# A change to a kernel

A Trainium2 kernel in Tile for eight cores. Each change is traced through the code before it is run; then its result is given, and at the end why.

## The inputs

From the reference program:

~~~python
D_MODEL = 1024
BATCH = 1
SEQ = 2048
DEPTH = 1
SB_HEAD_DIM = 64
SB_WIDTH = D_MODEL // 2
SB_HEADS = SB_WIDTH // SB_HEAD_DIM
GLA_HEADS = 4
GLA_WIDTH = D_MODEL - SB_WIDTH
GLA_DV = GLA_WIDTH // GLA_HEADS
GLA_DK = GLA_DV // 2
GLA_KEY_WIDTH = GLA_HEADS * GLA_DK
GLA_GATE_RANK = 16
GLA_GATE_NORMALIZER = 16.0
GLA_CHUNK = 64
Q_BLOCK = 128
D_FF = 2816
CONV_WIDTH = 3
EPS = 1e-6
IN_SPLITS = (SB_WIDTH, SB_WIDTH, SB_WIDTH,
             GLA_KEY_WIDTH, GLA_KEY_WIDTH, GLA_WIDTH,
             GLA_GATE_RANK, GLA_WIDTH)
IN_COLS = sum(IN_SPLITS)
kernel_name = "hybrid_stickbreak_gla_convffn"
_drawn_inputs = setup_float32
def setup_float32(seed: int = 0) -> dict:
    key = jax.random.key(0)
    ks = jax.random.split(key, 16)
    nrm = lambda k, shape, s: jax.random.normal(k, shape, dtype=jnp.float32) * s
    gain = lambda k, shape: 1.0 + 0.02 * jax.random.normal(k, shape, dtype=jnp.float32)
    return {
        "x": nrm(ks[0], (BATCH, SEQ, D_MODEL), 1.0),
        "attn_norm_g": gain(ks[1], (DEPTH, D_MODEL)),
        "w_in": nrm(ks[2], (DEPTH, D_MODEL, IN_COLS), D_MODEL ** -0.5),
        "w_gate_up": nrm(ks[3], (DEPTH, GLA_GATE_RANK, GLA_KEY_WIDTH), GLA_GATE_RANK ** -0.5),
        "b_gate_up": nrm(ks[4], (DEPTH, GLA_KEY_WIDTH), 0.1),
        "sb_out_g": gain(ks[5], (DEPTH, SB_WIDTH)),
        "gla_out_g": gain(ks[6], (DEPTH, GLA_WIDTH)),
        "w_out": nrm(ks[7], (DEPTH, D_MODEL, D_MODEL), D_MODEL ** -0.5),
        "ffn_norm_g": gain(ks[8], (DEPTH, D_MODEL)),
        "w_ffn_up": nrm(ks[9], (DEPTH, D_MODEL, 2 * D_FF), D_MODEL ** -0.5),
        "conv_w": nrm(ks[10], (DEPTH, CONV_WIDTH, 2 * D_FF), CONV_WIDTH ** -0.5),
        "conv_b": nrm(ks[11], (DEPTH, 2 * D_FF), 0.01),
        "w_ffn_down": nrm(ks[12], (DEPTH, D_FF, D_MODEL), D_FF ** -0.5),
        "final_norm_g": gain(ks[13], (D_MODEL,)),
    }
def setup_float32(seed=0):
    import zlib
    import numpy as np
    out = dict(_drawn_inputs(seed))
    spreads = {}
    factors = {'b_gate_up': 3.629,
     'sb_out_g': 4.625,
     'gla_out_g': 7.774,
     'ffn_norm_g': 4.874,
     'conv_b': 8.0,
     'final_norm_g': 2.743}
    for name, (base, spread) in spreads.items():
        noise = np.random.default_rng([zlib.crc32(name.encode()), seed]).standard_normal(out[name].shape)
        drawn = base * np.exp(spread * noise) if base else spread * noise
        out[name] = __import__('jax').numpy.asarray(drawn.astype(out[name].dtype))
    for name, factor in factors.items():
        out[name] = (out[name] * factor).astype(out[name].dtype)
    return out
def setup_inputs():
    return {k: jnp.asarray(v).astype(jnp.bfloat16) for k, v in setup_float32(0).items()}
~~~

## The kernel

This version passes the check below. Parts that the changes do not touch are left out, as marked.

~~~python
import numpy as np
import ml_dtypes
import concourse.bass as bass
from concourse import mybir
F32 = mybir.dt.float32
BF16 = mybir.dt.bfloat16
F16 = mybir.dt.float16
ALU = mybir.AluOpType
ACT = mybir.ActivationFunctionType
S = 2048
D = 1024
FF = 2816
# ... lines 13 to 16 left out
ECLAMP = 1e19
TW = 264
# ... lines 19 to 21 left out
def _consts(nc):
    ident = np.eye(128, dtype=np.float32)
    u = np.arange(128)[:, None]
    s = np.arange(128)[None, :]
    strict = (u < s).astype(np.float32)
    gla = ((u <= s) & (u // 64 == s // 64)).astype(np.float32)
    lo = np.zeros((128, 128), np.float32)
    lo[:64, :] = 1.0
    ones = np.ones((128, 128), np.float32)
    gla4 = np.tile(gla, (1, 4))
    scan = np.tile((np.arange(512) % 64 != 0).astype(np.float32)[None, :], (128, 1))
    cb = np.concatenate([ident, strict, lo, ones, gla4, scan], 1).astype(ml_dtypes.bfloat16)
    tri = (u >= s).astype(np.float32)
    ch = np.concatenate([tri, ones], 1).astype(np.float16)
    sel = np.zeros((8, 22, 8), np.float32)
    for r in range(8):
        for j in range(2):
            if r > 0:
                sel[r, 2 * r + j, j] = 1.0
            for c in range(1, 4):
                sel[r, 14 + 2 * c + j, 2 * c + j] = 1.0
    sel = sel.astype(ml_dtypes.bfloat16)
    return (
        nc.inline_tensor(cb, name="cst_bf"),
        nc.inline_tensor(ch, name="cst_h"),
        nc.inline_tensor(sel, name="cst_sel"),
    )
def kernel(tc, ins, outs):
    nc = tc.nc
    x = ins["x"]
    out = outs[0]
    pid = nc.partition_id()
    hh = pid // 2
    cb_d, ch_d, sel_d = _consts(nc)
    pers = tc.alloc_tile_pool(name="pers", bufs=1)
    p2 = tc.alloc_tile_pool(name="p2", bufs=1)
    p1 = tc.alloc_tile_pool(name="p1", bufs=1, side="right")
    ps = tc.alloc_tile_pool(name="ps", bufs=1, space=bass.MemoryType.PSUM)
    nc.scalar.preload_act_table_set("natural_log_exp_and_others")
    cb = pers.tile([128, 1536], BF16, name="cb")
    xn = pers.tile([128, 2, D], BF16, name="xn")
    def xload(c, eng):
        eng.dma_start(
            out=xn[(c % 2) * 64:(c % 2) * 64 + 64, c // 2, :],
            in_=x[0, bass.ds(pid * 64 + c * 512, 64), :],
        )
    stg0 = p1.tile([8, 128], BF16, name="stg0")
    xload(0, nc.sync)
    xload(1, nc.scalar)
    nc.sync.dma_start(out=cb[:, 0:128], in_=cb_d[:, 0:128])
    nc.scalar.dma_start(out=stg0[:], in_=ins["attn_norm_g"][0, :].rearrange("(r p) -> r p", p=128))
    xload(2, nc.sync)
    xload(3, nc.scalar)
    ident = cb[:, 0:128]
    m_strict = cb[:, 128:256]
    ones_lo = cb[:, 256:384]
    ones_b = cb[:, 384:512]
    m_gla4 = cb[:, 512:1024]
    m_scan = cb[:, 1024:1536]
    ch = pers.tile([128, 256], F16, name="ch")
    tri_h = ch[:, 0:128]
    ones_h = ch[:, 128:256]
    w1 = p1.tile([128, 8, 512], BF16, name="w1")
    wlr = p1.tile([128, 8, 16], BF16, name="wlr")
    wg = p1.tile([16, 64], BF16, name="wg")
    w_in = ins["w_in"]
    def wcol(dst, off, n, eng):
        eng.dma_start(out=dst, in_=w_in[0, :, bass.ds(off, n)].rearrange("(k p) c -> p k c", p=128))
    wcol(w1[:, :, 0:64], pid * 64, 64, nc.sync)
    wcol(w1[:, :, 64:128], pid * 64 + 512, 64, nc.sync)
    wcol(w1[:, :, 384:448], pid * 64 + 1024, 64, nc.sync)
    wcol(w1[:, :, 448:512], pid * 64 + 2048, 64, nc.sync)
    nc.sync.dma_start(out=wlr[:], in_=w_in[0, :, 2560:2576].rearrange("(k p) c -> p k c", p=128))
    nc.sync.dma_start(out=wg[:], in_=ins["w_gate_up"][0, :, bass.ds(hh * 64, 64)])
    wcol(w1[:, :, 320:384], pid * 64 + 2576, 64, nc.sync)
    wcol(w1[:, :, 128:192], hh * 64 + 1536, 64, nc.sync)
    wcol(w1[:, :, 192:256], hh * 64 + 1792, 64, nc.sync)
    nc.sync.dma_start(out=ch[:], in_=ch_d[:, :])
    nc.sync.dma_start(out=cb[:, 128:1536], in_=cb_d[:, 128:1536])
    bgb = pers.tile([128, 1], BF16, name="bgb")
    gout = pers.tile([128, 1], BF16, name="gout")
    nc.sync.dma_start(out=bgb[0:64, :], in_=ins["b_gate_up"][0, bass.ds(hh * 64, 64)].rearrange("(p o) -> p o", o=1))
    nc.sync.dma_start(out=gout[0:64, :], in_=ins["sb_out_g"][0, bass.ds(pid * 64, 64)].rearrange("(p o) -> p o", o=1))
# ... lines 105 to 114 stand in the diff
    for t in range(2):
        sq = p1.tile([128, D], BF16, name="sqx", tag="sqx", bufs=1)
        ssq = p1.tile([128, 1], F32, name="ssqx", tag="ssqx", bufs=2)
        nc.scalar.activation(sq[:], xn[:, t, :], ACT.Square, accum_out=ssq[:])
        rs = p1.tile([128, 1], F32, name="rsx", tag="rsx", bufs=2)
        nc.scalar.activation(rs[:], ssq[:], ACT.Ln, scale=1.0 / D, bias=epst[:])
        nc.scalar.activation(rs[:], rs[:], ACT.Exp, scale=-0.5)
        if t == 0:
            pt = psum([128, 8], BF16, "mm", 2)
            nc.tensor.transpose(pt[:], stg0[:], ident[0:8, 0:8])
            nc.vector.tensor_copy(g1[:], pt[:])
        xs = p1.tile([128, D], BF16, name="xs", tag="xs", bufs=2)
        nc.vector.tensor_scalar(xs[:], xn[:, t, :], rs[:], None, ALU.mult)
        pT = psum([128, 8, 128], BF16, "z", 2)
        for k in range(8):
            nc.tensor.transpose(pT[:, k, :], xs[:, k * 128:(k + 1) * 128], ident)
        for c2 in range(2):
            nc.vector.tensor_tensor(
                hown[:, 2 * t + c2, :, :].rearrange("p t k -> p k t"),
                pT[:, :, c2 * 64:c2 * 64 + 64],
                g1[:].unsqueeze(2).to_broadcast([128, 8, 64]),
                ALU.mult,
            )
    def bcast(pairs, **kw):
        with tc.collective(replica_groups=GROUPS, shared_outs=[d for d, _ in pairs], sems=len(pairs)) as cc:
            incs = [
                cc.remote_dma_broadcast_einops(d, sr, remote_sem=sm, **kw)
                for (d, sr), sm in zip(pairs, cc.sems)
            ]
            for (d, _), sm, inc in zip(pairs, cc.sems, incs):
                cc.wait_inc(sm, inc, acquire=[d])
    bcast(
        [
            (hT[:, c].rearrange("p r t k -> p r (t k)"), hown[:, c].rearrange("p t k -> p (t k)"))
            for c in range(4)
        ],
        repeat="R p f -> S p R f",
    )
    bgf = pers.tile([128, 1], F32, name="bgf")
    nc.vector.tensor_scalar(bgf[0:64, :], bgb[0:64, :], -1.0, None, ALU.mult)
    nc.vector.memset(bgf[64:128, :], 0.0)
# ... lines 156 to 161 stand in the diff
    Pv = p2.tile([64, 32, 2, 64], BF16, name="Pv")
    dec = p2.tile([64, 32], F32, name="dec")
# ... lines 164 to 170 stand in the diff
    nc.gpsimd.memset(kn2[0:64, :, 1, :], 0.0)
    rcv_g = pers.tile([128, 8, TW], BF16, name="rcv_g")
    oT = pers.tile([128, 8, TW], BF16, name="oT")
# ... lines 174 to 180 stand in the diff
    def up_load(dst, i0, n, k, eng):
        return eng.dma_start(
            out=dst[:, k, :, :],
            in_=w_up[0, k * 128:(k + 1) * 128, :].rearrange("p (h c) -> p h c", h=2)[:, :, i0 * 128:(i0 + n) * 128],
        )
    gate_inst = None
    late = []
    stgA = p2.tile([88, 128], BF16, name="stgA")
    stgB = p2.tile([96, 128], BF16, name="stgB")
    nc.sync.dma_start(out=stgA[:], in_=ins["conv_w"][0, 0:2, :].rearrange("t (r p) -> (t r) p", p=128))
    nc.sync.dma_start(out=stgB[0:44, :], in_=ins["conv_w"][0, 2, :].rearrange("(r p) -> r p", p=128))
    nc.sync.dma_start(out=stgB[44:88, :], in_=ins["conv_b"][0, :].rearrange("(r p) -> r p", p=128))
    nc.sync.dma_start(out=stgB[88:96, :], in_=ins["ffn_norm_g"][0, :].rearrange("(r p) -> r p", p=128))
    cw = pers.tile([128, 184], F32, name="cw")
    xh = pers.tile([22, D], BF16, name="xh")
    nc.vector.memset(xh[0:2, :], 0.0)
    for r in range(1, 8):
        nc.scalar.dma_start(out=xh[2 * r:2 * r + 2, :], in_=x[0, r * 64 - 2:r * 64, :])
    for c in range(1, 4):
        nc.scalar.dma_start(out=xh[14 + 2 * c:16 + 2 * c, :], in_=x[0, bass.ds(pid * 64 + (c * 512 - 2), 2), :])
# ... lines 201 to 234 stand in the diff
                c = c0
# ... lines 236 to 371 stand in the diff
            for a in range(2):
                n = 8 * c + 2 * t + a
# ... lines 374 to 469 stand in the diff
        p3 = tc.alloc_tile_pool(name="p3", bufs=1, side="right")
        wuB = p3.tile([128, 8, 2, (NI - NA) * 128], BF16, name="wuB")
# ... lines 472 to 502 stand in the diff
            mybir.DependencyInfo(mybir.DependencyClass.Sync, mybir.DependencyReason.DATA), reason="late weights",
        )
    exchange([3], False)
    p2.release()
    p4 = tc.alloc_tile_pool(name="p4", bufs=1)
    actT = p4.tile([128, NI, 256], BF16, name="actT")
    early = p4.tile([128, NE, 2, 192], BF16, name="early")
    def ffn_up(i, c0, n, tags, hold=False):
        nt = n * 66
        cols = slice(c0 * 66, c0 * 66 + nt)
        wt, ii = (wuA, i) if i < NA else (wuB, i - NA)
        res = []
        for hx in range(2):
            f = hx * NI + i
            p = psum([128, 512], F32, tags[(2 * i + hx) % len(tags)], 2)
            for k in range(8):
                nc.tensor.matmul(
                    p[:, 0:nt], wt[:, k, hx, ii * 128:(ii + 1) * 128], x1g[:, k, cols], start=(k == 0), stop=(k == 7)
                )
            pv = p[:, 0:nt].rearrange("p (c t) -> p c t", t=66)
            cv = p4.tile([128, 4, 64], F32, name="cv", tag="cv", bufs=3)
            nc.scalar.activation(
                cv[:, 0:n, :], pv[:, :, 2:66], ACT.Identity, bias=cw[:, 132 + f:133 + f], scale=cw[:, 88 + f:89 + f]
            )
            nc.vector.scalar_tensor_tensor(
                cv[:, 0:n, :], pv[:, :, 1:65], cw[:, 44 + f:45 + f], cv[:, 0:n, :], ALU.mult, ALU.add
            )
            if hold:
                c2 = early[:, i, hx, :].rearrange("p (c t) -> p c t", t=64)
            elif hx == 0:
                c2 = p4.tile([128, 4, 64], F32, name="c2", tag="c2", bufs=2)
            else:
                c2 = p4.tile([128, 4, 64], BF16, name="c3", tag="c3", bufs=3)
            nc.vector.scalar_tensor_tensor(
                c2[:, 0:n, :], pv[:, :, 0:64], cw[:, f:f + 1], cv[:, 0:n, :], ALU.mult, ALU.add
            )
            res.append(c2)
        if hold:
            return
        sl = p4.tile([128, 4, 64], BF16, name="sl", tag="sl", bufs=3)
        nc.scalar.activation(sl[:, 0:n, :], res[0][:, 0:n, :], ACT.Silu)
        nc.vector.tensor_tensor(
# ... lines 545 to 553 stand in the diff
    x1c = p4.tile([128, 8, 256], BF16, name="x1c")
    for m in range(8):
        nc.gpsimd.tensor_copy(
            x1c[:, m, :].rearrange("p (c t) -> p c t", t=64),
            x1[:, m, :].rearrange("p (c t) -> p c t", t=66)[:, :, 2:66],
        )
    wd = p4.tile([128, NI, D], BF16, name="wd")
    for q in range(2):
        nc.sync.dma_start(
            out=wd[:, q * 11:(q + 1) * 11, :],
            in_=ins["w_ffn_down"][0, q * 1408:(q + 1) * 1408, :].rearrange("(i p) d -> p i d", p=128),
        )
# ... lines 566 to 574 stand in the diff
    nhalf = p4.tile([128, 1], F32, name="nhalf")
    nc.vector.memset(nhalf[:], -0.5)
    for t in range(2):
        sqj = p4.tile([128, 512], BF16, name="sqj", tag="sqj", bufs=1)
        s2 = p4.tile([128, 2], F32, name="s2", tag="s2", bufs=2)
        pp = []
        for n2 in range(2):
            p = psum([128, 512], F32, "z" if n2 == 0 else "L", 2)
            pp.append(p)
            for m in range(4):
                nc.tensor.matmul(
                    p[:, m * 128:(m + 1) * 128],
                    x1c[:, 4 * n2 + m, t * 128:(t + 1) * 128],
                    ident,
                    start=(m == 0), stop=False, skip_group_check=True,
                )
            for i in range(NI):
                nc.tensor.matmul(
                    p[:], actT[:, i, t * 128:(t + 1) * 128], wd[:, i, n2 * 512:(n2 + 1) * 512],
                    start=False, stop=(i == NI - 1), skip_group_check=True,
                )
            nc.scalar.activation(sqj[:], p[:], ACT.Square, accum_out=s2[:, n2:n2 + 1])
        rr = p4.tile([128, 1], F32, name="rr", tag="rr", bufs=2)
        nc.vector.tensor_tensor(rr[:], s2[:, 0:1], s2[:, 1:2], ALU.add)
        nc.vector.tensor_scalar(rr[:], rr[:], 1.0 / D, EPS, ALU.mult, ALU.add)
        nc.gpsimd.tensor_tensor(rr[:], rr[:], nhalf[:], ALU.pow)
        for n2 in range(2):
            nc.vector.scalar_tensor_tensor(
                yb[:, t, n2 * 512:(n2 + 1) * 512], pp[n2][:], rr[:], gfin[:, n2 * 512:(n2 + 1) * 512], ALU.mult, ALU.mult
            )
        every = p5.tile([128, 8, D], BF16, name="every", tag="every", bufs=2)
        bcast([(every[:], yb[:, t, :])], repeat="R p f -> S p R f")
        for c2 in range(2):
            (nc.sync if c2 == 0 else nc.scalar).dma_start(
                out=out[0, :, :].rearrange("(c r t) d -> c t r d", r=8, t=64)[2 * t + c2],
                in_=every[c2 * 64:(c2 + 1) * 64, :, :],
            )
    ps.release()
    p4.release()
    p5.release()
    pers.release()
~~~

## The check

Each version is built for the chip and then run in the instruction-level simulator with its race detector on. The run must end, and the outputs must be finite and agree with the reference within bounds. A version can fail by a data race, a semaphore race, a deadlock, NaN or inf, wrong values, a read of memory that it has not written, or a refusal by the build. The simulator fills memory that was never written with NaN and refuses most reads of bytes that still belong to an earlier tile. Tile gives a tile its slot at its first write; tiles of one tag take their slots in the order in which the code first writes them, while other ready work may be reordered; a deadlock over slots is found when the kernel is built.

## Change 1, to the kernel above

~~~diff
--- before.py
+++ after.py
@@ -105,10 +105,11 @@
     nc.sync.dma_start(out=gout[64:128, :], in_=ins["gla_out_g"][0, bass.ds(pid * 64, 64)].rearrange("(p o) -> p o", o=1))
     epst = pers.tile([128, 1], F32, name="epst")
     nc.vector.memset(epst[:], EPS)
-    wm = p1.tile([128, 512], BF16, name="wm")
+    wm = p1.tile([128, 256], BF16, name="wm")
     nc.vector.memset(wm[:], 0.5)
+    banks = {"mm": 1, "my": 1, "g": 1, "O": 1, "z": 2, "L": 2}
     def psum(shape, dt, tag, bufs):
-        return ps.tile(shape, dt, name=tag, tag=tag, bufs=bufs)
+        return ps.tile(shape, dt, name=tag, tag=tag, bufs=banks[tag])
     hT = p1.tile([128, 4, 8, 64, 8], BF16, name="hT")
     hown = p1.tile([128, 4, 64, 8], BF16, name="hown")
     g1 = p1.tile([128, 8], F32, name="g1")
@@ -156,6 +157,10 @@
     goutf = pers.tile([128, 1], F32, name="goutf")
     nc.vector.tensor_copy(goutf[0:64, :], gout[0:64, :])
     nc.vector.tensor_scalar(goutf[64:128, :], gout[64:128, :], -1.0, None, ALU.mult)
+    wmp = psum([128, 512], F32, "L", 2)
+    with tc.high_priority(offset=-300):
+        for _ in range(60):
+            nc.tensor.matmul(wmp[:, 0:256], wm[:, 0:128], wm[:], start=True, stop=True)
     qd = p2.tile([64, S], BF16, name="qd")
     kiT = p2.tile([64, S], BF16, name="kiT")
     kn2 = p2.tile([128, 16, 2, 64], BF16, name="kn2")
@@ -164,7 +169,7 @@
     qk = p2.tile([128, S], BF16, name="qk")
     kT = p2.tile([128, S], BF16, name="kT")
     vn = p2.tile([128, 16, 192], BF16, name="vn")
-    snd_s = p2.tile([64, 4, 8, 66], BF16, name="snd_s")
+    snd_s = [p2.tile([64, 8, 66], BF16, name=f"snd_s{c}") for c in range(4)]
     nc.gpsimd.memset(kT[64:128, :], 0.0)
     nc.gpsimd.memset(Pv[:, 0, :, :], 0.0)
     nc.gpsimd.memset(kn2[64:128, :, 0, :], 0.0)
@@ -174,7 +179,7 @@
     snd_g = pers.tile([128, 8, 4, 66], BF16, name="snd_g")
     x1 = pers.tile([128, 8, TW], BF16, name="x1")
     nc.vector.memset(snd_g[:, 0, 0, 0:2], 0.0)
-    nc.vector.memset(snd_s[:, 0, 0, 0:2], 0.0)
+    nc.vector.memset(snd_s[0][:, 0, 0:2], 0.0)
     wo = pers.tile([128, 8, D], BF16, name="wo")
     wuA = pers.tile([128, 8, 2, NA * 128], BF16, name="wuA")
     w_up = ins["w_ffn_up"]
@@ -201,34 +206,50 @@
     sel = pers.tile([22, 8], BF16, name="sel")
     nc.scalar.dma_start(out=sel[:], in_=sel_d[bass.ds(pid, 1), :, :].rearrange("o a b -> (o a) b"))
     W = p2
+    class Queue:
+        def __init__(self, eng):
+            self._eng = eng
+        def __getattr__(self, name):
+            fn = getattr(self._eng, name)
+            def call(*a, **k):
+                return tc.keep_in_program_order(fn(*a, **k))
+            return call
+    T, V, A, G = Queue(nc.tensor), Queue(nc.vector), Queue(nc.scalar), Queue(nc.gpsimd)
     def exchange(chunks, with_gla):
-        pairs = [(oT[0:64, :, c * 66:(c + 1) * 66], snd_s[:, c]) for c in chunks]
+        pairs = [(oT[0:64, :, c * 66:(c + 1) * 66], snd_s[c][:]) for c in chunks]
         if with_gla:
             pairs.append((rcv_g[:], snd_g[:].rearrange("p s c t -> p s (c t)")))
         bcast(pairs, rearrange="R p S f -> S p R f")
     x1g = snd_g[:].rearrange("p s c t -> p s (c t)")
     x1q = rcv_g
     rfb = pers.tile([128, TW], BF16, name="rfb")
+    gate = []
+    st = [None]
     def gla_norm():
         for h in range(4):
             pg = psum([128, 512], F32, "g", 1)
             for a in range(2):
-                nc.tensor.matmul(pg[:, 0:TW], ones_lo, rcv_g[:, 2 * h + a, :], start=(a == 0), stop=(a == 1))
+                T.matmul(pg[:, 0:TW], ones_lo, rcv_g[:, 2 * h + a, :], start=(a == 0), stop=(a == 1))
             rg = pers.tile([128, TW], F32, name="rg", tag="rg", bufs=1)
-            nc.scalar.activation(rg[64:128, :], pg[64:128, 0:TW], ACT.Ln, scale=1.0 / 128, bias=epst[64:128, :])
-            nc.scalar.activation(rg[64:128, :], rg[64:128, :], ACT.Exp, scale=-0.5)
-            for a in range(2):
-                nc.vector.tensor_tensor(oT[64:128, 2 * h + a, :], rcv_g[64:128, 2 * h + a, :], rg[64:128, :], ALU.mult)
+            yield
+            A.activation(rg[64:128, :], pg[64:128, 0:TW], ACT.Ln, scale=1.0 / 128, bias=epst[64:128, :])
+            yield
+            A.activation(rg[64:128, :], rg[64:128, :], ACT.Exp, scale=-0.5)
+            yield
+            V.tensor_tensor(
+                oT[64:128, 2 * h:2 * h + 2, :], rcv_g[64:128, 2 * h:2 * h + 2, :],
+                rg[64:128, :].unsqueeze(1).to_broadcast([64, 2, TW]), ALU.mult,
+            )
     def w_out(c0, n, mg, act, tags):
         nt = n * 66
         cols = slice(c0 * 66, c0 * 66 + nt)
         for gi, m0 in enumerate(range(0, 8, mg)):
-            p = psum([128, 512], F32, tags[gi % len(tags)], 2)
+            p = psum([128, 512], F32, tags[gi % len(tags)], None)
             for mi in range(mg):
                 ms = slice((m0 + mi) * 128, (m0 + mi + 1) * 128)
                 b0 = mi * nt
                 pv = p[:, b0:b0 + nt].rearrange("p (c t) -> p c t", t=66)
-                nc.tensor.matmul(
+                T.matmul(
                     pv[:, :, 0:2], xh[:, ms], sel[:, 2 * c0:2 * (c0 + n)].rearrange("p (c j) -> p c j", j=2),
                     start=(mi == 0), stop=False, skip_group_check=True,
                 )
@@ -236,136 +257,159 @@
                 while c < c0 + n:
                     w = 2 if (c % 2 == 0 and c + 1 < c0 + n) else 1
                     o0 = (c % 2) * 64
-                    nc.tensor.matmul(
+                    T.matmul(
                         pv[:, c - c0:c - c0 + w, 2:66], xn[:, c // 2, ms], ident[:, o0:o0 + w * 64],
                         start=False, stop=False, skip_group_check=True,
                     )
                     c += w
                 for r in range(8):
-                    nc.tensor.matmul(
+                    T.matmul(
                         p[:, b0:b0 + nt], wo[:, r, ms], oT[:, r, cols], start=False, stop=(r == 7), skip_group_check=True
                     )
+                if not act:
+                    yield
             pp = p[:, 0:mg * nt].rearrange("p (m t) -> p m t", m=mg)
-            nc.vector.tensor_copy(x1[:, m0:m0 + mg, cols], pp)
+            xs_, xg_ = x1[:, m0:m0 + mg, cols], x1g[:, m0:m0 + mg, cols]
+            gcol = cw[:, 176 + m0:176 + m0 + mg].unsqueeze(2).to_broadcast([128, mg, nt])
+            V.tensor_copy(xs_, pp)
             if act:
-                nc.scalar.activation(x1q[:, m0:m0 + mg, cols], pp, ACT.Square)
-                eng = nc.vector
+                A.activation(x1q[:, m0:m0 + mg, cols], pp, ACT.Square)
+                V.tensor_tensor(xg_, xs_, gcol, ALU.mult)
             else:
-                eng = nc.gpsimd
-                eng.tensor_tensor(x1q[:, m0:m0 + mg, cols], x1[:, m0:m0 + mg, cols], x1[:, m0:m0 + mg, cols], ALU.mult)
-            eng.tensor_tensor(
-                x1g[:, m0:m0 + mg, cols], x1[:, m0:m0 + mg, cols],
-                cw[:, 176 + m0:176 + m0 + mg].unsqueeze(2).to_broadcast([128, mg, nt]), ALU.mult,
-            )
+                G.tensor_tensor(x1q[:, m0:m0 + mg, cols], xs_, xs_, ALU.mult)
+                G.tensor_tensor(xg_, xs_, gcol, ALU.mult)
+        if not act:
+            for _ in range(4):
+                yield
         p = psum([128, 512], F32, "g", 1)
         for m in range(8):
-            nc.tensor.matmul(p[:, 0:nt], ones_b, x1q[:, m, cols], start=(m == 0), stop=(m == 7))
+            T.matmul(p[:, 0:nt], ones_b, x1q[:, m, cols], start=(m == 0), stop=(m == 7))
+        yield
         rf = pers.tile([128, TW], F32, name="rg", tag="rg", bufs=1)
-        nc.scalar.activation(rf[:, 0:nt], p[:, 0:nt], ACT.Ln, scale=1.0 / D, bias=epst[:])
-        nc.scalar.activation(rfb[:, cols], rf[:, 0:nt], ACT.Exp, scale=-0.5)
-        nc.vector.tensor_tensor(
+        A.activation(rf[:, 0:nt], p[:, 0:nt], ACT.Ln, scale=1.0 / D, bias=epst[:])
+        A.activation(rfb[:, cols], rf[:, 0:nt], ACT.Exp, scale=-0.5)
+        yield
+        V.tensor_tensor(
             x1g[:, :, cols], x1g[:, :, cols], rfb[:, cols].unsqueeze(1).to_broadcast([128, 8, nt]), ALU.mult
         )
-    gate = []
-    st = [None]
-    def proj(c, col):
+    def proj(c, col, tag):
         hc = hT[:, c].rearrange("p r t k -> p (r t) k")
-        p = psum([128, 512], F32, "mm", 2)
+        p = psum([128, 512], F32, tag, None)
         for k in range(8):
-            nc.tensor.matmul(p[:], w1[:, k, col:col + 128], hc[:, :, k], start=(k == 0), stop=(k == 7))
+            T.matmul(p[:], w1[:, k, col:col + 128], hc[:, :, k], start=(k == 0), stop=(k == 7))
+            if k == 3:
+                yield
         return p
-    wmp = psum([128, 512], F32, "L", 2)
-    with tc.high_priority(offset=-300):
-        for _ in range(30):
-            nc.tensor.matmul(wmp[:], wm[:, 0:128], wm[:], start=True, stop=True)
     def proj_a(c):
         cs = slice(c * 512, (c + 1) * 512)
         hc = hT[:, c].rearrange("p r t k -> p (r t) k")
-        p = proj(c, 0)
-        i0 = nc.vector.tensor_copy(qk[:, cs], p[:])
-        if c == 1:
-            gate.append(i0)
-        nc.vector.tensor_copy(kT[0:64, cs], p[64:128, :])
-        p = psum([128, 4, 128], F32, "mm", 2)
+        p = yield from proj(c, 0, "mm")
+        i0 = V.tensor_copy(qk[:, cs], p[:])
+        gate.append(i0)
+        V.tensor_copy(kT[0:64, cs], p[64:128, :])
+        yield
+        p = psum([128, 4, 128], F32, "mm", None)
         for t in range(4):
             for k in range(8):
-                nc.tensor.matmul(
+                T.matmul(
                     p[:, t, :], hc[:, t * 128:(t + 1) * 128, k], w1[:, k, 384:512], start=(k == 0), stop=(k == 7)
                 )
-        nc.vector.tensor_copy(vn[:, 4 * c:4 * c + 4, 0:128], p[:])
-        nc.gpsimd.tensor_copy(vn[:, 4 * c:4 * c + 4, 128:192], vn[:, 4 * c:4 * c + 4, 64:128])
+            yield
+        V.tensor_copy(vn[:, 4 * c:4 * c + 4, 0:128], p[:])
+        G.tensor_copy(vn[:, 4 * c:4 * c + 4, 128:192], vn[:, 4 * c:4 * c + 4, 64:128])
     def fold():
-        plr = psum([16, 8, 128], BF16, "mm", 2)
+        plr = psum([16, 8, 128], BF16, "my", None)
         for k in range(8):
-            nc.tensor.transpose(plr[:, k, :], wlr[:, k, :], ident)
+            T.transpose(plr[:, k, :], wlr[:, k, :], ident)
         lrT = p1.tile([16, 8, 128], BF16, name="lrT")
-        nc.vector.tensor_copy(lrT[:], plr[:])
-        pgw = psum([128, 8, 64], F32, "mm", 2)
+        V.tensor_copy(lrT[:], plr[:])
+        yield
+        pgw = psum([128, 8, 64], F32, "my", None)
         for k in range(8):
-            nc.tensor.matmul(pgw[:, k, :], lrT[:, k, :], wg[:], start=True, stop=True)
-        nc.vector.tensor_scalar(w1[:, :, 256:320], pgw[:], -1.0, None, ALU.mult)
-        nc.vector.tensor_scalar(w1[:, :, 320:384], w1[:, :, 320:384], -1.0, None, ALU.mult)
+            T.matmul(pgw[:, k, :], lrT[:, k, :], wg[:], start=True, stop=True)
+        V.tensor_scalar(w1[:, :, 256:320], pgw[:], -1.0, None, ALU.mult)
+        V.tensor_scalar(w1[:, :, 320:384], w1[:, :, 320:384], -1.0, None, ALU.mult)
+        yield
     def gla(c):
         cs = slice(c * 512, (c + 1) * 512)
-        p = proj(c, 256)
+        p = yield from proj(c, 256, "my")
         xm = W.tile([128, 512], F32, name="xm", tag="xm", bufs=1)
-        nc.vector.tensor_scalar(xm[:], p[:], bgf[:], 40.0, ALU.add, ALU.min)
-        nc.scalar.activation(xm[:], xm[:], ACT.Exp)
-        nc.scalar.activation(xm[:], xm[:], ACT.Ln, bias=1.0)
+        V.tensor_scalar(xm[:], p[:], bgf[:], 40.0, ALU.add, ALU.min)
+        yield
+        A.activation(xm[:], xm[:], ACT.Exp)
+        yield
+        A.activation(xm[:], xm[:], ACT.Ln, bias=1.0)
+        yield
+        na = W.tile([64, 512], F32, name="na", tag="na", bufs=1)
+        V.scalar_tensor_tensor(na[:], p[0:64, :], bgf[0:64, :], xm[0:64, :], ALU.add, ALU.max)
         sig = W.tile([128, 512], BF16, name="sig", tag="sig", bufs=1)
-        nc.scalar.activation(sig[64:128, :], xm[64:128, :], ACT.Exp, scale=-1.0)
-        na = W.tile([64, 512], F32, name="na", tag="na", bufs=1)
-        nc.vector.scalar_tensor_tensor(na[:], p[0:64, :], bgf[0:64, :], xm[0:64, :], ALU.add, ALU.max)
+        A.activation(sig[64:128, :], xm[64:128, :], ACT.Exp, scale=-1.0)
+        yield
+        bb = W.tile([64, 512], F32, name="bb", tag="bb", bufs=1)
+        V.tensor_tensor_scan(bb[:], m_scan[0:64, :], na[:], 0.0, ALU.mult, ALU.add)
+        yield
         sog = W.tile([128, 512], BF16, name="sog", tag="sog", bufs=2)
-        nc.vector.scalar_tensor_tensor(
+        V.scalar_tensor_tensor(
             sog[64:128, :], p[64:128, :], goutf[64:128, :], sig[64:128, :], ALU.mult, ALU.mult
         )
-        bb = W.tile([64, 512], F32, name="bb", tag="bb", bufs=1)
-        nc.vector.tensor_tensor_scan(bb[:], m_scan[0:64, :], na[:], 0.0, ALU.mult, ALU.add)
         eb = W.tile([128, 512], F32, name="eb", tag="eb", bufs=1)
-        nc.scalar.activation(eb[0:64, :], bb[:], ACT.Exp, scale=-1.0 / 16)
-        nc.scalar.activation(eb[64:128, :], bb[:], ACT.Exp, scale=1.0 / 16)
-        nc.vector.tensor_copy(dec[:, 8 * c:8 * c + 8], eb[0:64, 63:512:64])
-        p = proj(c, 128)
-        nc.vector.scalar_tensor_tensor(qd[0:64, cs], p[0:64, :], 0.125, eb[0:64, :], ALU.mult, ALU.mult)
-        nc.vector.tensor_tensor(kiT[0:64, cs], p[64:128, :], eb[64:128, :], ALU.mult)
+        A.activation(eb[0:64, :], bb[:], ACT.Exp, scale=-1.0 / 16)
+        yield
+        A.activation(eb[64:128, :], bb[:], ACT.Exp, scale=1.0 / 16)
+        V.tensor_copy(dec[:, 8 * c:8 * c + 8], eb[0:64, 63:512:64])
+        p = yield from proj(c, 128, "my")
+        yield
+        V.tensor_tensor(kiT[0:64, cs], p[64:128, :], eb[64:128, :], ALU.mult)
+        yield
+        ke = W.tile([64, 8, 64], BF16, name="ke", tag="ke", bufs=1)
+        V.tensor_tensor(
+            ke[:], kiT[0:64, cs].rearrange("p (n t) -> p n t", t=64),
+            dec[:, 8 * c:8 * c + 8].unsqueeze(2).to_broadcast([64, 8, 64]), ALU.mult,
+        )
+        V.scalar_tensor_tensor(qd[0:64, cs], p[0:64, :], 0.125, eb[0:64, :], ALU.mult, ALU.mult)
+        yield
         pk = psum([128, 4, 64], BF16, "g", 1)
         for t in range(4):
-            nc.tensor.transpose(pk[:, t, :], kiT[0:64, c * 512 + t * 128:c * 512 + (t + 1) * 128], ident[0:64, 0:64])
-        nc.vector.tensor_copy(kn2[0:64, 4 * c:4 * c + 4, 0, :], pk[0:64])
-        nc.vector.tensor_copy(kn2[64:128, 4 * c:4 * c + 4, 1, :], pk[64:128])
+            T.transpose(
+                pk[:, t, :], ke[:, 2 * t:2 * t + 2, :].rearrange("p a b -> p (a b)"), ident[0:64, 0:64]
+            )
+        V.tensor_copy(kn2[0:64, 4 * c:4 * c + 4, 0, :], pk[0:64])
+        V.tensor_copy(kn2[64:128, 4 * c:4 * c + 4, 1, :], pk[64:128])
+        yield
         pkv = psum([64, 8, 64], F32, "g", 1)
         for t in range(4):
             for a in range(2):
-                nc.tensor.matmul(
+                T.matmul(
                     pkv[:, 2 * t + a, :], kn2[:, 4 * c + t, a, :], vn[:, 4 * c + t, 64:128], start=True, stop=True
                 )
+        yield
         Tc = W.tile([64, 8, 64], F32, name="Tc", tag="Tc", bufs=2)
         for n in range(8):
             g = 8 * c + n
             if g == 0:
-                nc.vector.tensor_copy(Tc[:, 0, :], pkv[:, 0, :])
+                V.tensor_copy(Tc[:, 0, :], pkv[:, 0, :])
             else:
                 prv = Tc[:, n - 1, :] if n else st[0][:, 7, :]
-                nc.vector.scalar_tensor_tensor(Tc[:, n, :], prv, dec[:, g - 1:g], pkv[:, n, :], ALU.mult, ALU.add)
+                V.scalar_tensor_tensor(Tc[:, n, :], prv, dec[:, g:g + 1], pkv[:, n, :], ALU.mult, ALU.add)
+            if n % 2 == 1:
+                yield
         st[0] = Tc
         n0 = 8 * c
         n1 = min(8 * c + 8, 31)
-        nc.gpsimd.tensor_tensor(
-            Pv[:, n0 + 1:n1 + 1, :, :],
-            Tc[:, 0:n1 - n0, :].unsqueeze(2).to_broadcast([64, n1 - n0, 2, 64]),
-            dec[:, n0:n1].unsqueeze(2).unsqueeze(3).to_broadcast([64, n1 - n0, 2, 64]),
-            ALU.mult,
+        G.tensor_copy(
+            Pv[:, n0 + 1:n1 + 1, :, :], Tc[:, 0:n1 - n0, :].unsqueeze(2).to_broadcast([64, n1 - n0, 2, 64])
         )
         pa = psum([128, 4, 128], F32, "g", 1)
         for t in range(4):
             b0 = c * 512 + t * 128
-            nc.tensor.matmul(pa[:, t, :], kiT[:, b0:b0 + 128], qd[:, b0:b0 + 128], start=True, stop=True)
+            T.matmul(pa[:, t, :], kiT[:, b0:b0 + 128], qd[:, b0:b0 + 128], start=True, stop=True)
         am = W.tile([128, 4, 128], BF16, name="am", tag="am", bufs=1)
-        nc.vector.tensor_tensor(am[:].rearrange("p a b -> p (a b)"), pa[:].rearrange("p a b -> p (a b)"), m_gla4, ALU.mult)
+        V.tensor_tensor(am[:].rearrange("p a b -> p (a b)"), pa[:].rearrange("p a b -> p (a b)"), m_gla4, ALU.mult)
+        yield
+        yield
         po = psum([128, 512], F32, "g", 1)
         for t in range(4):
-            nc.tensor.matmul(
+            T.matmul(
                 po[:, t * 128:(t + 1) * 128], vn[:, 4 * c + t, 64:192], am[:, t, :],
                 start=(t == 0), stop=False, skip_group_check=True,
             )
@@ -374,96 +418,128 @@
                 if n == 0:
                     continue
                 q0 = t * 128 + a * 64
-                nc.tensor.matmul(
+                T.matmul(
                     po[:, q0:q0 + 64],
                     Pv[:, n, :, :].rearrange("p a b -> p (a b)"),
                     qd[:, c * 512 + q0:c * 512 + q0 + 64],
                     start=False, stop=True, skip_group_check=True,
                 )
-        nc.scalar.activation(
-            snd_g[0:64, :, c, 2:66], po[0:64, :].rearrange("p (a b) -> p a b", a=8), ACT.Square
-        )
-        nc.vector.tensor_tensor(
+        yield
+        A.activation(snd_g[0:64, :, c, 2:66], po[0:64, :].rearrange("p (a b) -> p a b", a=8), ACT.Square)
+        V.tensor_tensor(
             snd_g[64:128, :, c, 2:66],
             po[64:128, :].rearrange("p (a b) -> p a b", a=8),
             sog[64:128, :].rearrange("p (a b) -> p a b", a=8),
             ALU.mult,
         )
-        nc.gpsimd.tensor_copy(snd_g[:, 1:8, c, 0:2], snd_g[:, 0:7, c, 64:66])
+        G.tensor_copy(snd_g[:, 1:8, c, 0:2], snd_g[:, 0:7, c, 64:66])
         if c:
-            nc.gpsimd.tensor_copy(snd_g[:, 0, c, 0:2], snd_g[:, 7, c - 1, 64:66])
+            G.tensor_copy(snd_g[:, 0, c, 0:2], snd_g[:, 7, c - 1, 64:66])
+        yield
     def params():
-        pw = psum([128, 96], BF16, "g", 1)
-        nc.tensor.transpose(pw[:, 0:88], stgA[:], ident[0:88, 0:88])
-        nc.vector.tensor_copy(cw[:, 0:88], pw[:, 0:88])
-        pw = psum([128, 96], BF16, "g", 1)
-        nc.tensor.transpose(pw[:], stgB[:], ident[0:96, 0:96])
-        nc.vector.tensor_copy(cw[:, 88:184], pw[:])
-    def attn(c):
-        pO = psum([128, 4, 64], F32, "O", 1)
-        R = None
+        pw = psum([128, 96], BF16, "mm", None)
+        T.transpose(pw[:, 0:88], stgA[:], ident[0:88, 0:88])
+        V.tensor_copy(cw[:, 0:88], pw[:, 0:88])
+        yield
+        pw = psum([128, 96], BF16, "mm", None)
+        T.transpose(pw[:], stgB[:], ident[0:96, 0:96])
+        V.tensor_copy(cw[:, 88:184], pw[:])
+        yield
+    def sb_norm(c, onf):
+        oss = W.tile([128, 4], F32, name="oss", tag="oss", bufs=2)
+        for t in range(4):
+            osq = W.tile([128, 64], BF16, name="osq", tag="osq", bufs=4)
+            V.scalar_tensor_tensor(
+                osq[:], onf[:, t, :], 1.0, onf[:, t, :], ALU.mult, ALU.mult, accum_out=oss[:, t:t + 1]
+            )
+        yield
+        A.activation(oss[:], oss[:], ACT.Ln, scale=1.0 / 64, bias=epst[:])
+        A.activation(oss[:], oss[:], ACT.Exp, scale=-0.5)
+        yield
+        onb = W.tile([128, 4, 64], BF16, name="onb", tag="onb", bufs=1)
+        V.tensor_tensor(onb[:], onf[:], oss[:].unsqueeze(2).to_broadcast([128, 4, 64]), ALU.mult)
+        yield
+        pot = psum([64, 4, 128], BF16, "z", None)
+        for t in range(4):
+            T.transpose(pot[:, t, :], onb[:, t, :], ident)
+        yield
+        V.tensor_scalar(
+            snd_s[c][:, :, 2:66], pot[:].rearrange("p a (b t) -> p (a b) t", t=64), goutf[0:64, :], None, ALU.mult
+        )
+        V.tensor_copy(snd_s[c][:, 1:8, 0:2], snd_s[c][:, 0:7, 64:66])
+        if c:
+            V.tensor_copy(snd_s[c][:, 0, 0:2], snd_s[c - 1][:, 7, 64:66])
+    class Blk:
+        pass
+    blocks = []
+    for c in range(4):
         for j in range(4 * c + 3, -1, -1):
-            i = j - 4 * c
-            q0 = max(0, 128 * i)
-            z = psum([128, 512], F32, "z", 2)
-            nc.tensor.matmul(z[:, q0:], kT[:, j * 128:(j + 1) * 128], qk[:, c * 512 + q0:(c + 1) * 512], start=True, stop=True)
-            e = W.tile([128, 512], BF16, name="e", tag="e", bufs=3)
-            nc.scalar.activation(e[:, q0:], z[:, q0:], ACT.Exp, scale=0.125)
-            if i >= 0:
-                nc.vector.scalar_tensor_tensor(e[:, q0:q0 + 128], e[:, q0:q0 + 128], ECLAMP, m_strict, ALU.min, ALU.mult)
-                if q0 + 128 < 512:
-                    nc.vector.tensor_scalar(e[:, q0 + 128:], e[:, q0 + 128:], ECLAMP, None, ALU.min)
-            else:
-                nc.vector.tensor_scalar(e[:], e[:], ECLAMP, None, ALU.min)
-            sp = W.tile([128, 512], F16, name="sp", tag="sp", bufs=3)
-            nc.scalar.activation(sp[:, q0:], e[:, q0:], ACT.Ln, bias=1.0)
-            L = psum([128, 512], F32, "L", 2)
-            last = R is None
-            nc.tensor.matmul(L[:, q0:], tri_h, sp[:, q0:], start=True, stop=last, skip_group_check=True)
-            r0 = q0 + 128 if i >= 0 else 0
-            if not last:
-                nc.tensor.matmul(L[:, r0:], ones_h, R[:, r0:], start=False, stop=True, skip_group_check=True)
-            if j > 0:
-                Rn = W.tile([128, 512], F16, name="R", tag="R", bufs=3)
-                if i >= 0:
-                    nc.vector.tensor_copy(Rn[:, q0:q0 + 128], sp[:, q0:q0 + 128])
-                    if r0 < 512:
-                        nc.vector.tensor_tensor(Rn[:, r0:], R[:, r0:], sp[:, r0:], ALU.add)
-                else:
-                    nc.gpsimd.tensor_tensor(Rn[:], R[:], sp[:], ALU.add)
-                R = Rn
-            g = W.tile([128, 512], BF16, name="gg", tag="gg", bufs=2)
-            nc.scalar.activation(g[:, q0:], L[:, q0:], ACT.Exp, scale=-1.0)
-            w = W.tile([128, 512], BF16, name="ww", tag="ww", bufs=3)
-            nc.vector.tensor_tensor(w[:, q0:], e[:, q0:], g[:, q0:], ALU.mult)
-            for t in range(max(i, 0), 4):
-                nc.tensor.matmul(
-                    pO[:, t, :], w[:, t * 128:(t + 1) * 128], vn[:, j, 0:64],
-                    start=(j == 4 * c + 3), stop=(j == 0), skip_group_check=True,
-                )
-            for fn in hooks.get((c, j), ()):
-                fn()
-        oss = W.tile([128, 4], F32, name="oss", tag="oss", bufs=2)
-        osq = W.tile([128, 64], BF16, name="osq", tag="osq", bufs=2)
-        onf = W.tile([128, 4, 64], F32, name="onf", tag="onf", bufs=1)
-        nc.vector.tensor_copy(onf[:], pO[:])
-        for t in range(4):
-            nc.vector.scalar_tensor_tensor(
-                osq[:], onf[:, t, :], 1.0, onf[:, t, :], ALU.mult, ALU.mult, accum_out=oss[:, t:t + 1]
-            )
-        nc.scalar.activation(oss[:], oss[:], ACT.Ln, scale=1.0 / 64, bias=epst[:])
-        nc.scalar.activation(oss[:], oss[:], ACT.Exp, scale=-0.5)
-        onb = W.tile([128, 4, 64], BF16, name="onb", tag="onb", bufs=1)
-        nc.vector.tensor_tensor(onb[:], onf[:], oss[:].unsqueeze(2).to_broadcast([128, 4, 64]), ALU.mult)
-        pot = psum([64, 4, 128], BF16, "g", 1)
-        for t in range(4):
-            nc.tensor.transpose(pot[:, t, :], onb[:, t, :], ident)
-        nc.vector.tensor_scalar(
-            snd_s[:, c, :, 2:66], pot[:].rearrange("p a (b t) -> p (a b) t", t=64), goutf[0:64, :], None, ALU.mult
-        )
-        nc.vector.tensor_copy(snd_s[:, c, 1:8, 0:2], snd_s[:, c, 0:7, 64:66])
-        if c:
-            nc.vector.tensor_copy(snd_s[:, c, 0, 0:2], snd_s[:, c - 1, 7, 64:66])
+            b = Blk()
+            b.c, b.j, b.i = c, j, j - 4 * c
+            b.q0 = max(0, 128 * b.i)
+            b.first, b.last = j == 4 * c + 3, j == 0
+            blocks.append(b)
+    NB = len(blocks)
+    def at(k):
+        return blocks[k] if 0 <= k < NB else None
+    def st_z(b):
+        b.z = psum([128, 512], F32, "z", None)
+        T.matmul(
+            b.z[:, b.q0:], kT[:, b.j * 128:(b.j + 1) * 128], qk[:, b.c * 512 + b.q0:(b.c + 1) * 512], start=True, stop=True
+        )
+    def st_e(b):
+        e = b.e = W.tile([128, 512], BF16, name="e", tag="e", bufs=5)
+        q0 = b.q0
+        A.activation(e[:, q0:], b.z[:, q0:], ACT.Exp, scale=0.125)
+        if b.i >= 0:
+            V.scalar_tensor_tensor(e[:, q0:q0 + 128], e[:, q0:q0 + 128], ECLAMP, m_strict, ALU.min, ALU.mult)
+            if q0 + 128 < 512:
+                V.tensor_scalar(e[:, q0 + 128:], e[:, q0 + 128:], ECLAMP, None, ALU.min)
+        else:
+            V.tensor_scalar(e[:], e[:], ECLAMP, None, ALU.min)
+    def st_sp(b):
+        b.sp = W.tile([128, 512], F16, name="sp", tag="sp", bufs=3)
+        A.activation(b.sp[:, b.q0:], b.e[:, b.q0:], ACT.Ln, bias=1.0)
+    def st_R(k):
+        b, pb = blocks[k], at(k - 1)
+        if b.last:
+            return
+        Rn = b.R = W.tile([128, 512], F16, name="R", tag="R", bufs=3)
+        q0 = b.q0
+        if b.i >= 0:
+            V.tensor_copy(Rn[:, q0:q0 + 128], b.sp[:, q0:q0 + 128])
+            if q0 + 128 < 512:
+                V.tensor_tensor(Rn[:, q0 + 128:], pb.R[:, q0 + 128:], b.sp[:, q0 + 128:], ALU.add)
+        else:
+            G.tensor_tensor(Rn[:], pb.R[:], b.sp[:], ALU.add)
+    def st_L(k):
+        b, pb = blocks[k], at(k - 1)
+        b.L = psum([128, 512], F32, "L", None)
+        T.matmul(b.L[:, b.q0:], tri_h, b.sp[:, b.q0:], start=True, stop=b.first, skip_group_check=True)
+        if not b.first:
+            r0 = b.q0 + 128 if b.i >= 0 else 0
+            T.matmul(b.L[:, r0:], ones_h, pb.R[:, r0:], start=False, stop=True, skip_group_check=True)
+    def st_g(b):
+        b.g = W.tile([128, 512], BF16, name="gg", tag="gg", bufs=2)
+        A.activation(b.g[:, b.q0:], b.L[:, b.q0:], ACT.Exp, scale=-1.0)
+    def st_w(b):
+        b.w = W.tile([128, 512], BF16, name="ww", tag="ww", bufs=2)
+        V.tensor_tensor(b.w[:, b.q0:], b.e[:, b.q0:], b.g[:, b.q0:], ALU.mult)
+    pOs = [None]
+    norms = []
+    def st_av(b):
+        if b.first:
+            pOs[0] = psum([128, 4, 64], F32, "O", 1)
+        pO = pOs[0]
+        for t in range(max(b.i, 0), 4):
+            T.matmul(
+                pO[:, t, :], b.w[:, t * 128:(t + 1) * 128], vn[:, b.j, 0:64],
+                start=b.first, stop=b.last, skip_group_check=True,
+            )
+        if b.last:
+            onf = W.tile([128, 4, 64], F32, name="onf", tag="onf", bufs=1)
+            V.tensor_copy(onf[:], pO[:])
+            norms.append(sb_norm(b.c, onf))
     def big_weights():
         nonlocal p3, wuB
         p1.release()
@@ -472,31 +548,58 @@
         for k in range(8):
             up_load(wuB, NA, NI - NA, k, nc.sync)
     p3 = wuB = None
-    def exch_a():
+    def stream_x():
+        yield from proj_a(1)
+        yield from proj_a(2)
+        yield from params()
+        yield from proj_a(3)
+    def stream_y():
+        yield from fold()
+        for c in range(4):
+            yield from gla(c)
+        yield
         exchange(range(3), True)
-    hooks = {
-        (0, 2): [lambda: proj_a(1)],
-        (0, 0): [fold],
-        (1, 6): [lambda: gla(0)],
-        (1, 4): [lambda: proj_a(2)],
-        (1, 1): [params],
-        (2, 10): [lambda: gla(1)],
-        (2, 8): [lambda: proj_a(3)],
-        (2, 3): [lambda: gla(2)],
-        (3, 14): [lambda: gla(3), exch_a, big_weights],
-        (3, 6): [gla_norm],
-        (3, 3): [lambda: w_out(0, 3, 2, False, ["mm"])],
-    }
-    proj_a(0)
-    attn(0)
+        big_weights()
+        for _ in range(6):
+            yield
+        yield from gla_norm()
+        yield from w_out(0, 3, 2, False, ["my", "mm"])
+    sx, sy = stream_x(), stream_y()
+    def pull(s, n=1):
+        for _ in range(n):
+            if next(s, "end") == "end":
+                return
+    for _ in proj_a(0):
+        pass
     late.append(nc.sync.dma_start(out=wo[0:64, :, :], in_=ins["w_out"][0, 0:512, :].rearrange("(s p) d -> p s d", p=64)))
     late.append(nc.sync.dma_start(out=wo[64:128, :, :], in_=ins["w_out"][0, 512:1024, :].rearrange("(s p) d -> p s d", p=64)))
     for k in range(8):
         late.append(up_load(wuA, 0, NA, k, nc.sync))
-    attn(1)
-    attn(2)
-    attn(3)
-    gate_inst = gate[0]
+    for k in range(-2, NB + 3):
+        def on(d, fn):
+            if 0 <= k + d < NB:
+                fn(k + d)
+        on(-1, st_L)
+        on(2, lambda q: st_z(blocks[q]))
+        on(-2, lambda q: st_w(blocks[q]))
+        on(1, lambda q: st_e(blocks[q]))
+        if k >= 0:
+            pull(sy)
+        on(0, lambda q: st_sp(blocks[q]))
+        on(0, st_R)
+        pull(sx, 2 if k < 2 else 1)
+        on(-1, lambda q: st_g(blocks[q]))
+        if k >= 0:
+            pull(sy)
+        on(-2, lambda q: st_av(blocks[q]))
+        if norms:
+            pull(norms[-1])
+        if k >= 0 and k % 2 == 0:
+            pull(sy)
+    for s in (sx, sy, *norms):
+        for _ in s:
+            pass
+    gate_inst = gate[1]
     for ld in late:
         tc.add_manual_dep(
             ld.ins, gate_inst.ins.name,
@@ -545,9 +648,10 @@
             actT[:, i, c0 * 64:(c0 + n) * 64].rearrange("p (c t) -> p c t", t=64), sl[:, 0:n, :], res[1][:, 0:n, :], ALU.mult
         )
     with tc.high_priority(offset=400):
-        w_out(3, 1, 4, True, ["z"])
+        for _ in w_out(3, 1, 4, True, ["z"]):
+            pass
     for i in range(NE):
-        ffn_up(i, 0, 3, ["mm"], hold=True)
+        ffn_up(i, 0, 3, ["mm", "my"], hold=True)
     for i in range(0, NE, 3):
         nc.scalar.activation(early[:, i:i + 3, 0, :], early[:, i:i + 3, 0, :], ACT.Silu)
         nc.vector.tensor_tensor(actT[:, i:i + 3, 0:192], early[:, i:i + 3, 0, :], early[:, i:i + 3, 1, :], ALU.mult)
@@ -566,9 +670,9 @@
     gfin = p4.tile([128, D], BF16, name="gfin")
     nc.sync.dma_start(out=gfin[:], in_=ins["final_norm_g"][:].unsqueeze(0).to_broadcast([128, D]))
     for i in range(NE):
-        ffn_up(i, 3, 1, ["mm", "z", "L"])
+        ffn_up(i, 3, 1, ["mm", "z", "L", "my", "z", "L"])
     for i in range(NE, NI):
-        ffn_up(i, 0, 4, ["mm", "z", "L"])
+        ffn_up(i, 0, 4, ["mm", "z", "L", "my", "z", "L"])
     p3.release()
     p5 = tc.alloc_tile_pool(name="p5", bufs=1, side="right")
     yb = xn
~~~

### Trace

1. The hunks in order.
 - `wm` shrinks to 256 columns, and `banks` fixes the PSUM buffers per tag, with a new tag `my`.
 - The `wmp` warm-up moves earlier, with 60 matmuls of 256 columns.
 - `snd_s` becomes four tiles.
 - `Queue` wraps four engines with `keep_in_program_order`.
 - `gla_norm`, `w_out`, `proj`, `proj_a`, `fold`, `gla`, `params` and the norm become generators. The decay moves from `Pv` into a new tile `ke`.
 - `attn` becomes stages `st_z` to `st_av`, staggered over k = -2..42. `pot` moves to tag `z`.
 - `gate` now collects all four copies, and `gate[1]` is used.
 - The FFN tag lists change.

2. PSUM banks: 1+1+1+1+2+2 = 8, and every tile is at most 2 KiB per partition. `wmp` writes columns 0:256 from `wm[:]`, whose 256 columns are memset. It has no reader, so its L slot frees after the matmuls.

3. SBUF. `ke` adds 1024 B, two more `e` buffers add 2048, `osq` adds 256 and `ww` gives back 1024: p2 grows by 2304 B. Is there room beside `wuB`?
 - pers without `wuA` is 45536 B: 3072+4096+512 for `cb`, `xn`, `ch`; five small tiles at 160; 4×4224; `wo` 16384; `cw` 736; `xh` 2048; `sel` 32; `rfb` 544; `rg` 1056.
 - With NI = 2816/128 = 22, `wuA`+`wuB` take 22·4096 = 90112.
 - p2's fixed tiles take 39680. Its working tags take 34880: gla tags 17408, norm tags 2112, and e/sp/R/gg/ww 15360.
 - The sum is 210208. The Trainium skill's SBUF page gives about 208 KiB usable, so about 2,600 B remain.
 - While p1 is live the sum is 174656 + 4096·NA. NA is on a left-out line. NA = 9 gives 211520, and NA = 10 would have overflowed already in the passing code, which is 1792 B smaller there.

4. GLA recurrence. The old form was T_n = dec_{n-1}T_{n-1} + kv_n and P_{n+1} = dec_n T_n. The new `ke` carries dec_n, and `Tc[:, n, :]` = dec_n·prev + dec_n·kv_n, which is dec_n T_n. `Pv[:, n0 + 1...]` then copies it unchanged. At g = 0, `pkv` already holds the factor. `dec` is copied from `eb` before `ke` reads it. `kn2` feeds only `pkv`. The algebra agrees; one more bf16 rounding is minor.

5. Stage slots, one trip k.
 - z(k+2) needs the slot of z(k), read by e(k) at k-1.
 - e(k+1) with five buffers needs w(k-4), issued at k-2.
 - sp(k) needs L(k-3), issued at k-2. R(k) needs L(k-2), issued at k-1.
 - L(k-1) needs g(k-3), issued at k-2. g(k-1) needs w(k-3), issued at k-1. w(k-2) needs av(k-4), issued at k-2.
 
 Every last reader precedes the new first write. At a chunk start, i = 3 makes q0+128 = 512, so `pb.R` of a last block, which does not exist, is never touched.

6. Does `pot` in tag `z` close a cycle? Chunk 0 ends at block 3, so its `st_av` is at k = 5 and `pot` is written at k = 8. It takes z(9)'s slot, freed by e(9) in that trip. At k = 9, z(11) meets `pot` and z(10), both still held. It must wait for e(10), which ScalarE issues later in the text. That Exp needs only z(10), an `e` slot freed at k = 7, and earlier ScalarE work, none of it behind z(11). So the wait ends, provided order is kept per engine, as the class wraps one engine each. `pot` is read at the end of k = 9, and z(12) finds its slot free.

7. Does the exchange read `snd_s[2]` too early? Yields in `gla`: one in the first proj, then one each after xm, Exp, Ln, sig, scan and the first eb (7). The second proj yields and one follows (9). After that come kiT 10, ke/qd 11, kn2 12, pkv 13, the Tc loop 17, two after am 19, po 20, end 21. So 2 + 84 + 1 = 87 yields precede the exchange, which falls in pull 88. Pulls through k = 33 total 68+17 = 85, and k = 34 makes 88, so the exchange is at k = 34. Chunk 2 ends at block 23, with av at k = 25 and its norm ending at k = 29. The bytes are written first.

8. Stream x. Each `proj_a` yields six times, and its vn copy runs in pull 7. Pulls total 8 at k = 1 and grow by one per trip afterwards.
 - Chunk 1's qk copy is at k = -2 (z(4) needs it at k = 2), and its vn copy at k = 1 (av(4) at k = 6).
 - Chunk 2's vn copy is pull 13, k = 6. `params` takes pulls 13 and 14.
 - Chunk 3's qk copy is pull 16, k = 9, with use at k = 22; its vn copy is pull 21, k = 14.
 
 `big_weights` releases p1 at k = 34, after the last reads of `hT`, `w1` and `lrT`.

9. Single-buffer tags. `my`: xm, na and sog all read the first proj tile before `proj(c, 128, "my")` writes; kiT and qd read the second before the next gla. `g` runs pk, pkv, pa, po, each read before the next. `mm` belongs to stream x alone until `w_out`, which comes after stream x has ended. `O`: `onf` copies `pO` inside the last `st_av`, before the next chunk's first write.

10. Accumulation. `pO` sets start only on the first block, whose sole matmul is t = 3. By the Trainium skill's PSUM page, that clears the whole bank's bits over the quadrants written, so later columns overwrite and then add. Yields inside open groups let other matmuls through, but into other banks.

11. Tail. Through k = 42 there are 108 pulls of stream y, so `w_out(0, ...)` is partly done. The tail finishes it, then norm 3, whose first two steps ran at k = 41 and 42. `snd_s[3]` is complete before `exchange([3])`. It takes two columns from `snd_s[2]`, which was written long before.

12. The gate. `gate[1]` is still chunk 1's qk copy, but now the late loads are traced before it. Could a load wait on something that waits for it? That copy needs only `hT` and `w1`; neither `wo` nor `wuA` is upstream. The edge is drawn after both instructions exist. No cycle appears, though the builder's handling of an edge to a later instruction is not printed.

13. Operands. `ke`'s two inputs start at partition 0. The wider `gla_norm` multiply has both at 64. GpSimd touches only SBUF in the Pv copy and in `w_out`. In the FFN, `mm` and `my` alternate per half and the tiles are consumed before reuse.

14. Weighing. No wrong index, early read or slot cycle was found. The riskiest new access is z(11) behind `pot`, closed by `A.activation(e[:, q0:], b.z[:, q0:], ACT.Exp, scale=0.125)`, which needs nothing later from TensorE. What remains is the forward gate edge and the SBUF margin. The forecast is a pass.

Verdict before the run: it passes the check (chance of passing: 75 in 100).

### Result

The version passed the check.

## Why change 1 passed

A near version deadlocked:

~~~text
concourse.bass_interp.DeadlockException: Deadlock detected!
Tile mm_761 (needed by I-762, InstMatmult from kernel.py::215) is waiting for a slot of tag 'mm' (without tag= or offset=, a tile's tag is its name) of pool 'ps' (bufs=1); all of that tag's slots are held by mm_739.
If the tiles on a line above must be live at the same time, raise bufs= for their tag or give some of them another tag.
Core 0, ins I-763, InstMatmult from kernel.py::215 deadlocked waiting for instruction I-762, InstMatmult from kernel.py::215 to start in instruction I-763
[cut]
~~~

From that version to this one:

~~~diff
--- before.py
+++ after.py
@@ -460,5 +460,5 @@
         V.tensor_tensor(onb[:], onf[:], oss[:].unsqueeze(2).to_broadcast([128, 4, 64]), ALU.mult)
         yield
-        pot = psum([64, 4, 128], BF16, "mm", None)
+        pot = psum([64, 4, 128], BF16, "z", None)
         for t in range(4):
             T.transpose(pot[:, t, :], onb[:, t, :], ident)
~~~

The place most likely to break is `pot`, written in the middle of the other streams' work. The rule comes from the code and the message: a tile cannot take a slot whose holder is finished only by instructions placed later on the same ordered queue.

In the near version `pot` used tag `mm`, for which `banks` gives one buffer. `proj` yields at `if k == 3:` with its tile half accumulated. At k = 8 the fifteenth pull of `sx` issues the first four matmuls of `proj_a(3)` into an `mm` tile and yields. In the same trip the norm of chunk 0 reaches `pot`. Its transposes then stand on TensorE before the other four matmuls, which come with pull 16 at k = 9. Neither can go first. The message has `mm_761` waiting while `mm_739` holds the tag's only slot; these are `pot` and that projection tile. If tiles and instructions share one numbering, as `mm_761` and I-762 suggest, the gap fits: four projection matmuls, the tile and Exp of `st_g`, the `po` tile with its eleven matmuls and three matmuls of `st_av` fill 740 to 760. A deadlock over slots is found when the kernel is built.

With `"z"`, every other tile of that tag in the loop is finished by the one matmul of `st_z`, and ScalarE's Exp in `st_e` frees it. `pot` takes the slot of z(9), read by e(9) earlier in trip 8. z(11) waits only for e(10), which needs nothing later from TensorE.

On a chip. No chip run of this version is shown, and a pass in the simulator leaves that open.

The trace in hindsight. The forecast was right, and step 6 decided it: it followed `pot` through the `z` slots and showed that z(11)'s wait ends. Three steps have false words. Step 5, "Every last reader precedes the new first write": this leaves `pot` out, because z(11) takes the slot of z(10) and e(10) is issued after z(11), as step 6 itself says. Step 9, "`mm` belongs to stream x alone until `w_out`": `pt` and `proj_a(0)` also write it, both before the loop. Step 13, "In the FFN, `mm` and `my` alternate per half": that holds for the `hold=True` calls; the six-entry list gives mm/z, L/my, z/L in turn. None of these moves the verdict. Step 3 rested on `NA`, which is left out, and step 12 on unprinted handling of the edge to a later instruction. The pass settles both doubts as far as the build and simulator go.

To carry over. When interleaved generators share a one-buffer PSUM tag on a queue kept in program order, check at each yield which tile is still half written, and whether another stream asks for that tag before the remaining matmuls are issued.
